# A change to a kernel

A Trainium2 kernel in Tile. Each change is traced through the code before it is run; then its result is given, and at the end why.

## The inputs

From the reference program:

~~~python
D_MODEL = 1024
BATCH = 1
SEQ = 256
DEPTH = 2
CTX_LEN = 256
GRID_W = 64
D_MIX = D_MODEL
EPS = 1e-6
F32 = jnp.float32
LRU_WIDTH = D_MIX // 4
LRU_HEADS = 4
LRU_HD = LRU_WIDTH // LRU_HEADS
CONV_W = 4
RG_C = 8.0
DA_WIDTH = D_MIX // 4
DA_HEADS = 4
DA_VD = DA_WIDTH // DA_HEADS
DA_QD = DA_VD // 2
ROPE_THETA = 10000.0
Q_BLOCK = 128
SG_WIDTH = D_MIX // 4
SG_HEADS = 4
SG_HD = SG_WIDTH // SG_HEADS
SG_CHUNK = 128
HG_WIDTH = D_MIX // 4
HG_HEADS = 4
HG_HD = HG_WIDTH // HG_HEADS
HG_CHUNK = 64
N_EXPERTS = 16
N_GROUPS = 4
EXP_PER_GROUP = N_EXPERTS // N_GROUPS
TOP_K = 2
D_EXPERT = 512
IN_COLS = 2 * LRU_WIDTH + 3 * DA_WIDTH + 2 * SG_WIDTH + 5 * HG_WIDTH
SPLITS = (2 * LRU_WIDTH, 2 * LRU_WIDTH + 3 * DA_WIDTH, 2 * LRU_WIDTH + 3 * DA_WIDTH + 2 * SG_WIDTH)
kernel_name = 'hybrid_parallel_heads_diffusion_block'
~~~

The reference program's inputs, by name, type and shape:

~~~text
x: float32 [1, 256, 1024]
c: float32 [1, 1024]
ctx: float32 [1, 256, 1024]
c_ctx: float32 [1024]
w_ada: float32 [2, 1024, 6144]
b_ada: float32 [2, 6144]
norm1_g: float32 [2, 1024]
norm2_g: float32 [2, 1024]
w_in: float32 [2, 1024, 3072]
w_out: float32 [2, 1024, 1024]
lru_conv_w: float32 [2, 4, 256]
lru_conv_b: float32 [2, 256]
lru_wr: float32 [2, 2, 4, 64, 64]
lru_br: float32 [2, 2, 256]
lru_wi: float32 [2, 2, 4, 64, 64]
lru_bi: float32 [2, 2, 256]
lru_lam: float32 [2, 2, 256]
da_lam: float32 [2, 4, 32]
da_subln_g: float32 [2, 64]
sg_norm_g: float32 [2, 256]
sg_w: float32 [2, 4, 128, 128]
sg_b: float32 [2, 4, 128]
hg_lb: float32 [2, 2, 256]
hg_norm_g: float32 [2, 256]
router_w: float32 [1024, 16]
router_b: float32 [16]
moe_w1: float32 [2, 16, 1024, 512]
moe_w3: float32 [2, 16, 1024, 512]
moe_w2: float32 [2, 16, 512, 1024]
final_norm_g: float32 [1024]
~~~

## The kernel

This version passes the check below. Parts that the changes do not touch are left out, as marked.

~~~python
# ... lines 1 to 4 stand in the diff
import concourse.tile as tile
from concourse import mybir
F32 = mybir.dt.float32
F32R = mybir.dt.float32r
BF16 = mybir.dt.bfloat16
I32 = mybir.dt.int32
U8 = mybir.dt.uint8
AF = mybir.ActivationFunctionType
ALU = mybir.AluOpType
AX = mybir.AxisListType
P = 128
D = 1024
KB = D // P
L = 2
NE = 16
# ... lines 20 to 32 stand in the diff
    for h in range(4):
        hgf += list(range(_C0["ffw"] + 64 * h, _C0["ffw"] + 64 * h + 64))
# ... lines 35 to 43 stand in the diff
    o = 0
    for name, n in [("c", 8), ("cc", 8), ("lb", 8)]:
        PRM[name] = (o, n)
# ... lines 47 to 72 left out
def _constants():
# ... lines 74 to 98 left out
    pt = np.zeros((P, 4, 3))
# ... lines 100 to 103 left out
    mk = np.zeros((P, 7, 2, 64), np.float32)
    s = np.arange(P)
    for lev in range(7):
# ... lines 107 to 113 left out
def _kblk(w, cols):
    n = w.shape[0] // P
    return np.ascontiguousarray(w[:, cols].reshape(n, P, len(cols)).transpose(1, 0, 2)).reshape(P, n * len(cols))
def pack(i):
# ... lines 118 to 121 left out
    a["wada"] = np.ascontiguousarray(i["w_ada"])
    a["bada"] = np.ascontiguousarray(i["b_ada"])
    win = np.zeros((L, 12, P, 2048), f)
    wout = np.zeros((L, 4, P, 2048), f)
    for l in range(L):
        j = 0
        for _, kind, cols in _win_groups():
            if kind == "F":
                win[l, j] = _kblk(i["w_in"][l], cols)
                j += 1
            else:
                win[l, j] = _kblk(i["w_in"][l][:512], cols)
                win[l, j + 1] = _kblk(i["w_in"][l][512:], cols)
                j += 2
        for n in range(2):
            for kh in range(2):
                wout[l, 2 * n + kh] = _kblk(i["w_out"][l][512 * kh:512 * kh + 512], range(512 * n, 512 * n + 512))
# ... lines 139 to 169 left out
    lw = np.zeros((L, 2, P, 2, 2, P), f)
    for ri, n in enumerate(("lru_wr", "lru_wi")):
        w = i[n]
        for h in range(4):
            b, s = h // 2, (h % 2) * 64
            lw[:, b, s:s + 64, :, ri, s:s + 64] = w[:, :, h].transpose(0, 2, 1, 3)
    a["lruw"] = lw.reshape(L, 2, P, 512)
# ... lines 177 to 183 stand in the diff
    return a
class Kern:
    def __init__(self, tc, I, out, ctx, dbg=None):
        self.tc, self.nc, self.I, self.out, self.dbgd = tc, tc.nc, I, out, dbg
        pool = lambda n, b, **k: ctx.enter_context(tc.tile_pool(name=n, bufs=b, **k))
        self.cp = pool("const", 1)
        self.rawp = pool("raw", NRAW)
# ... lines 191 to 199 left out
    def nm(self, s):
        self.uid += 1
        return f"{s}_{self.uid}"
    def dbg(self, name, ap):
        if self.dbgd is not None and name in self.dbgd:
            self.nc.sync.dma_start(self.dbgd[name], ap)
    def psmm(self):
        return self.mmp.tile([P, 512], F32, tag="mm", name=self.nm("mm"))
    def pstp(self):
        return self.tpp.tile([P, 512], F32, tag="tp", name=self.nm("tp"))
    def pspp(self):
        return self.ppp.tile([P, 2, 512], F32, tag="pp", name=self.nm("pp"))
    def pg(self, tag, *shape, dt=F32):
        return self.pgp.tile([P, *shape], dt, tag=tag, name=self.nm(tag), bufs=BUFS[self.scope][tag])
    def act(self, tag, dt):
        return self.ac.tile([P, 512], dt, tag=tag, name=self.nm(tag))
    def hilo(self):
        return self.act("ah", F32R), self.act("al", F32R)
    @contextmanager
# ... lines 219 to 234 stand in the diff
        return t
    def split(self, ap, n=1024):
        nc = self.nc
        hi = self.hip.tile([P, n], F32R, tag="hi", name=self.nm("hi"))
        lo = self.lop.tile([P, n], F32R, tag="lo", name=self.nm("lo"))
        nc.scalar.copy(hi, ap)
        nc.vector.tensor_tensor(lo, ap, hi.bitcast(F32), op=ALU.subtract)
        return hi, lo
    def splitx(self, hi, lo, src, hi_eng="act"):
# ... lines 244 to 248 left out
        nc.vector.tensor_tensor(lo, src, hi.bitcast(F32), op=ALU.subtract)
    def mm3(self, out, Lh, Ll, Rh, Rl, first, last):
        nc = self.nc
        nc.tensor.matmul(out, lhsT=Lh, rhs=Rh, start=first, stop=False)
        nc.tensor.matmul(out, lhsT=Lh, rhs=Rl, start=False, stop=False)
        nc.tensor.matmul(out, lhsT=Ll, rhs=Rh, start=False, stop=last)
    def rsqrt(self, ms, n, tag):
        nc = self.nc
        t = self.s([P, n], tag + "t", I32)
        nc.vector.tensor_scalar(t, ms.bitcast(I32), 1, None, op0=ALU.logical_shift_right)
        y = self.s([P, n], tag + "y", I32)
        nc.vector.tensor_scalar(y, t, -1.0, float(0x5F3759DF), op0=ALU.mult, op1=ALU.add)
# ... lines 261 to 267 stand in the diff
            y2 = self.s([P, n], tag + "z")
            nc.vector.scalar_tensor_tensor(y2, u, 1.5, y, op0=ALU.add, op1=ALU.mult)
            y = y2
        return y
    def rstd(self, ssq, n, dim, tag):
        ms = self.s([P, n], tag + "ms")
        self.nc.vector.tensor_scalar(ms, ssq, 1.0 / dim, EPS, op0=ALU.mult, op1=ALU.add)
        return self.rsqrt(ms, n, tag)
    def setup(self):
        nc, I, cp = self.nc, self.I, self.cp
        self.prm = cp.tile([P, NPRM], F32, name="prm")
        nc.scalar.dma_start(self.prm, I["prm"])
        self.cst = cp.tile([P, NCST], F32, name="cst")
        nc.scalar.dma_start(self.cst, I["cst"])
        self.mk = cp.tile([P, 7, 2, 64], U8, name="mk")
# ... lines 283 to 289 stand in the diff
        nc.gpsimd.tensor_copy(self.ub, self.C("U"))
        self.ones_b = cp.tile([P, P], BF16, name="ones_b")
        nc.gpsimd.memset(self.ones_b, 1.0)
        self.iota_b = cp.tile([P, P], BF16, name="iota_b")
        nc.gpsimd.tensor_copy(self.iota_b, self.C("iota"))
# ... lines 295 to 354 left out
        self.h2d = [self.dr.tile([512 - 256 * l, D], F32, name=f"h2d{l}") for l in range(L)]
        self.ybd = [self.dr.tile([1024 - 512 * l, D], F32, name=f"ybd{l}") for l in range(L)]
        self.x2d = [self.dr.tile([512 - 256 * l, D], F32, name=f"x2d{l}") for l in range(L)]
        self.x1d = self.dr.tile([256, D], F32, name="x1d")
# ... lines 359 to 361 left out
    def C(self, n):
# ... lines 363 to 366 left out
        return self.prm[:, o:o + w]
    def R(self, n):
        o, w = ROW[n]
# ... lines 370 to 391 stand in the diff
            for part, dst in ((0, sh), (1, a1)):
                for jj in range(2):
                    nc.vector.tensor_copy(dst[:, jj * 4:jj * 4 + 4, :], v[:, 2 * part + jj, :, 0:2])
            g = self.Pm(("g1", l))[:, :, None].to_broadcast([P, KB, 2])
            nc.vector.scalar_tensor_tensor(a1, a1, 1.0, g, op0=ALU.add, op1=ALU.mult)
            self.sh1[l], self.A1[l] = sh, a1
        else:
# ... lines 399 to 405 stand in the diff
        self.nc.scalar.dma_start(t, m.to_broadcast([P, D]))
        return t
    def bcrow(self, src):
        t = self.pg("bc", D)
        self.nc.scalar.dma_start(t, bass.AP(tensor=src.tensor, offset=src.offset, ap=[[0, P], [1, D]]))
        return t
# ... lines 412 to 415 left out
    def ln1(self, l, xt):
        nc = self.nc
        ssq = self.s([P, 4], "ssq")
        xs = []
# ... lines 420 to 426 left out
        self.hhi, self.hlo = [], []
        for k in range(KB):
            pt = self.pstp()
            for i in range(4):
                nc.tensor.transpose(pt[:, i * P:(i + 1) * P], xs[i][:, k * P:(k + 1) * P], self.ident)
            full = self.pg("full", 512)
            for c in range(2):
                sl = slice(256, 512) if c == 0 else slice(0, 256)
                nc.scalar.activation(full[:, sl], pt[:, sl], AF.Identity, bias=self.sh1[l][:, k, c:c + 1],
                                     scale=self.A1[l][:, k, c:c + 1])
            hi, lo = self.hilo()
            self.splitx(hi, lo, full, "dve")
# ... lines 439 to 445 stand in the diff
            if kind == "F":
                raw = self.load(I["win"][l, j])
                j += 1
                ps = [self.psmm() for _ in range(2)]
                for h in range(2):
                    hi, lo = self.split(raw[:, h * 1024:(h + 1) * 1024])
                    for b in range(2):
                        for kk in range(4):
                            k = 4 * h + kk
                            c = slice(kk * 256 + b * P, kk * 256 + b * P + P)
                            self.mm3(ps[b], hi[:, c], lo[:, c], self.hhi[k], self.hlo[k], k == 0, k == KB - 1)
                for b in range(2):
                    getattr(self, "on_" + name)(l, b, ps[b])
            else:
                tiles = (0, 1, 2, 3) if (name == "iv" or l == 0) else (2, 3)
# ... lines 461 to 467 stand in the diff
            raw = self.load(src)
            parts += [self.split(raw[:, h * 1024:(h + 1) * 1024]) for h in range(2)]
        for pair in (tiles[:2], tiles[2:]):
            ps = {i: self.psmm() for i in pair}
            for q in range(4):
                hi, lo = parts[q]
                for i in pair:
                    for kk in range(2):
                        k = 2 * q + kk
                        c = slice(kk * 512, kk * 512 + 512)
                        t = slice((i - t0) * P, (i - t0 + 1) * P)
                        self.mm3(ps[i], xh[k][:, t], xl[k][:, t], hi[:, c], lo[:, c], k == 0, k == KB - 1)
            for i in pair:
                done(i, ps[i])
    def otiles(self, l):
        return (0, 1, 2, 3) if l == 0 else (2, 3)
    def on_hf0(self, l, b, ps):
        if b == 0:
            self.hf, self.ho = {}, {}
        self.hgate(l, b, ps)
# ... lines 488 to 495 left out
    def on_hq(self, l, b, ps):
# ... lines 497 to 499 left out
        for hh in range(2):
            q = self.hq[2 * b + hh] = self.pg("hq", 512)
            for w in range(2):
                nc.scalar.activation(q[w * 64:w * 64 + 64, :], ps[hh * 64:hh * 64 + 64, :], AF.Copy, scale=0.125)
    def on_iv(self, l, i, ps):
        if i == 0:
# ... lines 506 to 517 stand in the diff
        no = len(ot)
        hs = slice(h * 64, h * 64 + 64)
        cols = lambda i: slice(i * P, (i + 1) * P)
        f, B = self.hf[h], self.hq[h]
        A = self.pg("hA", 512)
        nc.vector.tensor_scalar(A, f, -1.0, 1.0, op0=ALU.mult, op1=ALU.add)
        acc = self.pg("hacc", no, P)
        idb = self.ident[:, None, :].to_broadcast([P, no, P])
        ps = self.pstp()
# ... lines 527 to 529 left out
        nc.vector.tensor_tensor(B, B, f, op=ALU.mult)
# ... lines 531 to 534 left out
        T = f
        for lev in range(7):
            m = 1 << lev
            pp = self.pspp()
            for n, i in enumerate(ot):
                c = cols(i)
                o = slice(n * 64, n * 64 + 64)
                qf = B[0:64, c].rearrange("p (b w m) -> p w b m", w=2, m=m)[:, 1]
# ... lines 543 to 563 stand in the diff
            nc.tensor.transpose(pp[:, 0, o], A[0:64, cols(i)], self.ident[0:64, 0:64])
            nc.tensor.transpose(pp[:, 1, o], B[64:128, cols(i)], self.ident[64:128, 64:128])
        kr = self.pg("hkr", 4, P)
        for w in range(2):
            nc.scalar.copy(kr[:, :, w * 64:w * 64 + 64], pp[:, w, 0:256].rearrange("p (i d) -> p i d", d=64))
# ... lines 569 to 572 left out
        SS = self.pg("hS", 2, 4, 64)
        nc.gpsimd.memset(SS, 0.0)
        for w, rows, order in ((0, slice(0, 64), (0, 1, 2, 3)), (1, slice(64, 128), (1, 0, 3, 2))):
            S = SS[:, w]
# ... lines 577 to 586 left out
        ob = self.ho[h] = self.pg("ob", no * 64)
        nc.scalar.copy(ob, po[:, :no * 64])
    def on_gs(self, l, i, ps):
# ... lines 590 to 592 left out
        gv = self.gv[i] = self.pg("gv", 2, 256)
# ... lines 594 to 596 left out
        nc.vector.tensor_tensor(sg, sg, self.R(("gn", l)), op=ALU.mult)
        vs = self.pg("sv", 2, 256)
        v, scr = vs[:, 0], vs[:, 1]
        nc.scalar.activation(v, ps[:, 256:512], AF.Gelu_apprx_tanh)
        ssq = self.s([P, 1], "svq")
# ... lines 602 to 612 stand in the diff
            ssq = self.s([P, 2, no], "hoq")
            for hh in range(2):
                ob = self.ho[2 * hp + hh].rearrange("p (a d) -> p a d", d=64)
                nc.scalar.activation(scr[:, hh * no * 64:(hh + 1) * no * 64], self.ho[2 * hp + hh], AF.Square)
            nc.vector.reduce_sum(ssq.rearrange("p h a -> p (h a)"), scr.rearrange("p (a d) -> p a d", d=64), axis=AX.X)
            r = self.rstd(ssq.rearrange("p h a -> p (h a)"), 2 * no, 64, "ho").rearrange("p (h a) -> p h a", h=2)
            for hh in range(2):
                ob = self.ho[2 * hp + hh].rearrange("p (a d) -> p a d", d=64)
                nc.vector.tensor_tensor(ov[:, hh], ob, r[:, hh, :, None].to_broadcast([P, no, 64]), op=ALU.mult)
            pt = self.pstp()
            for n, i in enumerate(ot):
                on = o[:, n * P:(n + 1) * P]
                nc.vector.tensor_tensor(on, on, self.gv[i][:, 0, hp * P:(hp + 1) * P], op=ALU.mult)
                nc.tensor.transpose(pt[:, n * P:(n + 1) * P], on, self.ident)
            nc.scalar.copy(self.put_y(l, 6 + hp), pt[:, :no * P])
    def put_y(self, l, k):
        y = self.yf[k] = self.act("yf", F32)
        return y[:, :512 if l == 0 else 256]
# ... lines 631 to 649 left out
    def end_q(self, l):
        nc = self.nc
        sc = 32 ** -0.5
        ot = self.otiles(l)
        yb = [self.put_y(l, 2 + b) for b in range(2)]
        g = self.R(("dag", l))[:, None, :].to_broadcast([P, 4, 64])
        for a, i in enumerate(ot):
            nk = 512 if i >= 2 else 256
            o = self.pg("ao", 256)
            for h in range(4):
# ... lines 660 to 679 left out
                pt = self.pstp()
# ... lines 681 to 690 left out
            scr = self.pg("rp", 256)
            nc.vector.tensor_tensor(scr, o, o, op=ALU.mult)
            ssq = self.s([P, 4], "aoq")
# ... lines 694 to 698 left out
            pt = self.pstp()
            for b in range(2):
                nc.tensor.transpose(pt[:, b * P:(b + 1) * P], o[:, b * P:(b + 1) * P], self.ident)
            for b in range(2):
# ... lines 703 to 710 stand in the diff
        nc.gpsimd.memset(xp[:, :, 0:2], 0.0)
        nc.gpsimd.memset(xp[:, :, 258:259], 0.0)
        nc.scalar.copy(xp[:, :, 2:258], ps.rearrange("p (s t) -> p s t", s=2))
        cw, cb = self.Pm(("cw", l)), self.Pm(("cb", l))
        u = self.pg("lu", 2, 256)
        nc.vector.tensor_scalar(u, xp[:, :, 0:256], cw[:, b:b + 1], cb[:, b:b + 1], op0=ALU.mult, op1=ALU.add)
# ... lines 717 to 723 stand in the diff
            g = self.pg("X1", 2, 512)
            o = 2 * d + b
            for ri, bn in enumerate(("br", "bi")):
                nc.tensor.matmul(pp[:, ri], lhsT=lw[:, d * 2 + ri, :], rhs=u, start=True, stop=True)
                nc.scalar.activation(g[:, ri], pp[:, ri], AF.Sigmoid, bias=self.Pm((bn, l))[:, o:o + 1])
# ... lines 729 to 741 left out
            for sl in (slice(0, 256), slice(256, 512)):
                nc.vector.tensor_tensor_scan(rev(h[:, sl]), rev(a[:, sl]), rev(iu[:, sl]), init, op0=ALU.mult, op1=ALU.add)
                last = sl.stop - 1 if d == 0 else sl.start
# ... lines 745 to 759 stand in the diff
        if b == 0:
            self.sgw = self.pg("sgw", 4, P)
            nc.gpsimd.dma_start(self.sgw.rearrange("p a b -> p (a b)"), self.I["sgw"][l])
# ... lines 763 to 770 stand in the diff
            for hh in range(2):
                h = 2 * b + hh
                nc.tensor.matmul(pv[hh * 64:hh * 64 + 64, a * P:(a + 1) * P], lhsT=self.gv[i][:, 1, h * 64:h * 64 + 64],
                                 rhs=self.sgw[:, h, :], start=True, stop=True, skip_group_check=True,
                                 tile_position=(0, hh * 64))
# ... lines 776 to 782 stand in the diff
        w = len(ot) * P
        gt = {c: self.bcast(l, 2, c) for c in ((1, 0) if l == 0 else (0,))}
        yh, yl = [], []
        for k in range(KB):
            self.dbg(f"y{l}_{k}", self.yf[k][:, :w])
            hi, lo = self.hilo()
            self.splitx(hi[:, :w], lo[:, :w], self.yf[k][:, :w])
# ... lines 790 to 845 stand in the diff
        v4 = lambda t: t.rearrange("p (a e) -> p a e", e=16)
        bc = lambda t, n: t[:, :, None].to_broadcast([P, NT, n])
        f = lambda shape, tag, dt=F32: self.sx(shape, "r" + tag, dt)
        tt = nc.vector.tensor_tensor
        m = f([P, NT], "m")
        nc.vector.reduce_max(m, v4(lg), axis=AX.X)
        tt(v4(lg), v4(lg), bc(m, 16), op=ALU.subtract)
        sc = f([P, n16], "sc")
        nc.scalar.activation(sc, lg, AF.Exp)
        nc.vector.reduce_sum(m, v4(sc), axis=AX.X)
        nc.vector.reciprocal(m, m)
        tt(v4(sc), v4(sc), bc(m, 16), op=ALU.mult)
# ... lines 858 to 861 left out
        gs, b1, b2 = f([P, NT * 4], "gs"), f([P, NT * 4], "b1"), f([P, NT * 4], "b2")
# ... lines 863 to 866 left out
        tt(gs, gs, b1, op=ALU.add)
        g4 = lambda t: t.rearrange("p (a e) -> p a e", e=4)
# ... lines 869 to 878 left out
        _, og = onehot(gs, g4, 4, "w4", "g")
# ... lines 880 to 895 left out
        pp = self.pstp()
# ... lines 897 to 906 left out
        tt(v4(G), v4(oh1), bc(t1, 16), op=ALU.mult)
        tt(v4(G2), v4(oh2), bc(t2, 16), op=ALU.mult)
# ... lines 909 to 915 left out
        pt = self.C("pt").rearrange("p (a e) -> p a e", e=3)
# ... lines 917 to 940 left out
        self.dbg(f"posm{l}", posm)
        self.dbg(f"G{l}", oh1)
        self.dbg(f"cnt{l}", cnt)
# ... lines 944 to 959 stand in the diff
    def expert_slots(self, l, e0):
        nc = self.nc
        NT, posm, Rt = self.rt["NT"], self.rt["posm"], self.rt["R"]
        ps = self.pstp()
        for j in range(4):
            e = e0 + j
            for a in range(NT):
# ... lines 967 to 973 stand in the diff
        nc = self.nc
        tt = nc.vector.tensor_tensor
        rt = self.rt
        NT = rt["NT"]
        f = lambda shape, tag, dt=F32: self.sx(shape, "x" + tag, dt)
        sel, t = f([P, 16], "sel"), f([P, 16], "t")
        nc.vector.tensor_scalar(sel, rt["exc"], float(j), None, op0=ALU.is_le)
        nc.vector.tensor_scalar(t, rt["inc"], float(j), None, op0=ALU.is_gt)
        tt(sel, sel, t, op=ALU.mult)
        se, sb = f([P, 1], "se"), f([P, 1], "sb")
        tt(t, sel, self.C("e16"), op=ALU.mult)
        nc.vector.reduce_sum(se, t, axis=AX.X)
        sei = f([P, 1], "sei", I32)
        nc.vector.tensor_copy(sei, se)
        nc.vector.tensor_scalar(t, rt["exc"], -128.0, 128.0 * (j + 1), op0=ALU.mult, op1=ALU.add)
        tt(t, t, sel, op=ALU.mult)
        nc.vector.reduce_sum(sb, t, axis=AX.X)
        px = f([P, NT], "px")
        t2 = f([P, NT, 16], "t2")
        selb = sel[:, None, :].to_broadcast([P, NT, 16])
        tt(t2, rt["pos1"].rearrange("p (a e) -> p a e", e=16), selb, op=ALU.mult)
        nc.vector.reduce_sum(px, t2, axis=AX.X)
        nc.vector.tensor_scalar(px, px, sb, -1.0, op0=ALU.subtract, op1=ALU.add)
        Rx = f([P, NT, 8], "R", BF16)
        Rf = f([P, NT, 8], "Rf")
        R4 = rt["R"].rearrange("p (a e) c -> p a e c", e=16)
        for c in range(8):
            tt(t2, R4[:, :, :, c], selb, op=ALU.mult)
            nc.vector.reduce_sum(Rf[:, :, c], t2, axis=AX.X)
        nc.vector.tensor_copy(Rx, Rf)
        ps = self.pstp()
        for a in range(NT):
# ... lines 1006 to 1038 stand in the diff
    def expert(self, l, wsrc, src, dst, g):
        nc, tc = self.nc, self.tc
        NT = self.rt["NT"]
        xg = self.xgs[self.gi % 3]
        self.gi += 1
# ... lines 1044 to 1048 left out
        for b in range(2):
            pt = self.pstp()
            for k in range(4):
                nc.tensor.transpose(pt[:, k * P:(k + 1) * P], xg[:, (4 * b + k) * P:(4 * b + k + 1) * P], self.ident)
            hi, lo = self.hilo()
            self.splitx(hi, lo, pt)
            th.append(hi)
            tl.append(lo)
# ... lines 1057 to 1063 stand in the diff
                        k = c * 4 + hf * 2 + kk
                        t = slice((k % 4) * P, (k % 4) * P + P)
                        r = slice(kk * 512, kk * 512 + 512)
                        self.mm3(ph[:, w], th[k // 4][:, t], tl[k // 4][:, t], hi[:, r], lo[:, r], k == 0, k == KB - 1)
        s1 = self.pg("s1", 512)
        nc.scalar.activation(s1, ph[:, 0], AF.Silu)
        nc.vector.tensor_tensor(s1, s1, ph[:, 1], op=ALU.mult)
        pt = self.pstp()
        for k in range(4):
            nc.tensor.transpose(pt[:, k * P:(k + 1) * P], s1[:, k * P:(k + 1) * P], self.ident)
        eh, el = self.hilo()
# ... lines 1075 to 1081 stand in the diff
                for kk in range(2):
                    k = hf * 2 + kk
                    t = slice(k * P, k * P + P)
                    r = slice(kk * 512, kk * 512 + 512)
# ... lines 1086 to 1092 left out
    def combine(self, l):
        nc = self.nc
        ot = self.otiles(l)
        gt = {c: self.bcast(l, 5, c) for c in ((1, 0) if l == 0 else (0,))}
        xt = {}
# ... lines 1098 to 1111 left out
    def final(self, xt):
        nc = self.nc
        fg = self.bcrow(self.I["fg"])
        ssq = self.s([P, 4], "ssq")
        for a in range(2):
            scr = self.pg("xs", D)
# ... lines 1118 to 1123 left out
    def run(self):
        self.setup()
        with self.scoped("C"):
            xt = {i: self.xload(i, self.I["tok"]) for i in range(4)}
# ... lines 1128 to 1150 stand in the diff
                else:
                    self.final(xt)
def build(tc, I, out, dbg=None):
    with ExitStack() as ctx:
        Kern(tc, I, out, ctx, dbg).run()
def kernel(**inputs):
# ... lines 1157 to 1159 left out
    arrays, I = {}, {}
    for name, a in pack(inputs).items():
        arrays[f"in_{name}_dram"] = a
        I[name] = nc.dram_tensor(f"in_{name}_dram", a.shape, mybir.dt.from_np(a.dtype), kind="ExternalInput").ap()
# ... lines 1164 to 1168 left out
~~~

## The check

Each version is built for the chip and then run in the instruction-level simulator with its race detector on. The run must end, and the outputs must be finite and agree with the reference within bounds. A version can fail by a data race, a semaphore race, a deadlock, NaN or inf, wrong values, a read of memory that it has not written, or a refusal by the build. The simulator fills memory that was never written with NaN and refuses most reads of bytes that still belong to an earlier tile. Tile gives a tile its slot at its first write; tiles of one tag take their slots in the order in which the code first writes them, while other ready work may be reordered; a deadlock over slots is found when the kernel is built. The race detector takes semaphore waits and drains, with what follows from them, as order. Queue order serves between TensorE's matmuls and transposes, except in the row-tile case below; on another engine it does not order a compute instruction's write after an earlier compute instruction's read, whatever the distance. It also counts as data races, when nothing orders them, two engines on one PSUM bank and 32-partition quadrant, reads included; two matmuls from different row tiles of one tiling mode into one bank and quadrant; and two Pool instructions in which different Q7 cores both read or both write the same 16 partitions, the cores being counted from each operand's start partition. A wait on an engine's compute instruction covers its earlier compute instructions. Most reads of SBUF or PSUM bytes last written under another tensor's name are refused, padding included.

## Change 1, to the kernel above

~~~diff
--- before.py
+++ after.py
@@ -1,4 +1,5 @@
 import math
+from itertools import chain
 from contextlib import ExitStack, contextmanager
 import numpy as np
 import concourse.bass as bass
@@ -20,13 +21,16 @@
 EPS = 1e-6
 BIG = 8192.0
 BUFS = dict(
-    M=dict(hf=2, hq=4, hA=2, hacc=2, hT=1, hkr=1, hS=1, vi=4, ob=4, gv=4, sv=1, kq=4, ao=2, X1=2, X2=2, rp=1, lw=1,
-           xp=1, lu=1, sgw=1, sgb=1, md=1),
-    E=dict(bc=4, x=4, xs=1, tmp=2),
-    X=dict(xg=3, s1=2, y=2, raw2=7),
-    C=dict(mk=1, bc=2, x=4, y=2, xs=4, full=2, md=2),
+    M0=dict(hf=4, hq=4, hA=2, hacc=2, hT=1, hkr=1, hS=1, vi=4, ob=2, gv=4, sv=1, kq=4, ao=2, X1=2, X2=2, rp=1, lw=1,
+            xp=1, lu=1, lh=1, sgw=1, sgb=1, md=1),
+    M1=dict(hf=4, hq=4, hA=2, hacc=2, hT=1, hkr=1, hS=1, vi=4, ob=2, gv=2, sv=1, kq=4, ao=2, X1=2, X2=2, rp=1, lw=1,
+            xp=1, lu=1, lh=1, sgw=1, sgb=1, md=1, hx=1),
+    R=dict(raw2=5),
+    E=dict(bc=3, x=4, xs=1, tmp=2, hT=4, md=1),
+    X=dict(xg=3, s1=2, y=2, raw3=2),
+    C=dict(mk=1, bc=2, x=4, y=2, xs=4, full=2, md=1),
 )
-NRAW = 3
+NRAW = 2
 _C0 = dict(xa=0, ga=256, q=512, k=768, av=1024, u=1280, sv=1536, hq=1792, ffw=2048, fbw=2304, hi=2560, hg=2816)
 def _win_groups():
     hgf = []
@@ -35,9 +39,9 @@
         hgf += list(range(_C0["fbw"] + 64 * h, _C0["fbw"] + 64 * h + 64))
     r = lambda n: list(range(_C0[n], _C0[n] + 256))
     return [
-        ("hf0", "F", hgf[:256]), ("hq", "F", r("hq")), ("iv", "T", r("hi") + r("av")),
-        ("xa", "F", r("xa")), ("ga", "F", r("ga")), ("hf1", "F", hgf[256:]),
-        ("k", "F", r("k")), ("q", "F", r("q")), ("gs", "T", r("hg") + r("sv")), ("u", "F", r("u")),
+        ("hf0", "F", hgf[:256]), ("hq", "F", r("hq")), ("hf1", "F", hgf[256:]), ("iv", "T", r("hi") + r("av")),
+        ("gs", "T", r("hg") + r("sv")), ("k", "F", r("k")), ("q", "F", r("q")),
+        ("ga", "F", r("ga")), ("xa", "F", r("xa")), ("u", "F", r("u")),
     ]
 PRM = {}
 def _prm_layout():
@@ -177,7 +181,9 @@
     a["sgw"] = np.ascontiguousarray(i["sg_w"].transpose(0, 3, 1, 2)).reshape(L, P, 512)
     sb = i["sg_b"].reshape(L, 2, 2, P).transpose(0, 2, 1, 3)
     a["sgb"] = np.ascontiguousarray(np.broadcast_to(sb[:, :, None], (L, 2, 64, 2, P))).reshape(L, P, 256)
-    a["rw"] = _kblk(i["router_w"], range(16))
+    a["rw"] = np.zeros((P, 8, 32), f)
+    a["rw"][:, :, :16] = _kblk(i["router_w"], range(16)).reshape(P, 8, 16)
+    a["rw"] = a["rw"].reshape(P, 256)
     a["g2"] = np.ascontiguousarray(i["norm2_g"])
     a["fg"] = np.ascontiguousarray(i["final_norm_g"])
     a["cst"], a["mk"] = _constants()
@@ -219,16 +225,22 @@
     def scoped(self, name):
         with self.tc.tile_pool(name=self.nm(name), bufs=1) as p:
             self.pgp, self.scope = p, name
-            yield
+            yield p
     def s(self, shape, tag, dt=F32, bufs=None):
         return self.sp.tile(shape, dt, tag=tag, name=self.nm(tag), **({"bufs": bufs} if bufs else {}))
     def sx(self, shape, tag, dt=F32, bufs=1):
         return self.pgp.tile(shape, dt, tag=tag, name=self.nm(tag), bufs=bufs)
-    def load(self, src):
-        if self.scope == "X":
+    def load(self, src, experts=False):
+        if experts:
             self.wi += 1
-        if self.scope == "X" and self.wi % (NRAW + BUFS["X"]["raw2"]) >= NRAW:
-            t = self.pg("raw2", 2048)
+            n2, n3 = BUFS["R"]["raw2"], BUFS["X"]["raw3"]
+            r = self.wi % (n2 + n3 + NRAW)
+            if r < n2:
+                t = self.rp.tile([P, 2048], F32, tag="raw2", name=self.nm("raw"), bufs=n2)
+            elif r < n2 + n3:
+                t = self.pg("raw3", 2048)
+            else:
+                t = self.rawp.tile([P, 2048], F32, tag="raw", name=self.nm("raw"))
         else:
             t = self.rawp.tile([P, 2048], F32, tag="raw", name=self.nm("raw"))
         self.nc.sync.dma_start(t, src)
@@ -261,7 +273,7 @@
         y = y.bitcast(F32)
         h = self.s([P, n], tag + "h")
         nc.vector.tensor_scalar(h, ms, -0.5, None, op0=ALU.mult)
-        for it in range(4):
+        for it in range(3):
             u = self.s([P, n], tag + "u")
             nc.vector.tensor_tensor(u, y, y, op=ALU.mult)
             nc.vector.tensor_tensor(u, u, h, op=ALU.mult)
@@ -283,7 +295,7 @@
         self.row = cp.tile([P, NROW], F32, name="row")
         r = I["row"]
         nc.gpsimd.dma_start(self.row, bass.AP(tensor=r.tensor, offset=r.offset, ap=[[0, P], [1, NROW]]))
-        self.rw = cp.tile([P, KB, NE], F32, name="rw")
+        self.rw = cp.tile([P, KB, 32], F32, name="rw")
         nc.gpsimd.dma_start(self.rw.rearrange("p a b -> p (a b)"), I["rw"])
         self.ident = self.C("ident")
         self.ub = cp.tile([P, P], BF16, name="ub")
@@ -370,22 +382,23 @@
         return self.row[:, o:o + w]
     def ada(self, l, cg):
         nc, I = self.nc, self.I
-        bt = self.pg("md", 512)
-        for j in range(4):
-            c0 = cg * 2048 + j * 512
-            nc.gpsimd.dma_start(bt[32 * j:32 * j + 32, :], I["bada"][l:l + 1, c0:c0 + 512].to_broadcast([32, 512]))
         ps = self.psmm()
         for k in range(KB):
             w = self.load(I["wada"][l, k * P:(k + 1) * P, cg * 2048:(cg + 1) * 2048])
             for j in range(4):
                 nc.tensor.matmul(ps[32 * j:32 * j + 32, :], lhsT=self.cT[:, k, :], rhs=w[:, j * 512:(j + 1) * 512],
                                  start=(k == 0), stop=(k == KB - 1), skip_group_check=True, tile_position=(0, 32 * j))
-        md = bt
-        nc.vector.tensor_tensor(md, ps, bt, op=ALU.add)
+            if k < KB - 1:
+                yield
+        bt = self.pg("md", 512)
+        for j in range(4):
+            c0 = cg * 2048 + j * 512
+            nc.gpsimd.dma_start(bt[32 * j:32 * j + 32, :], I["bada"][l:l + 1, c0:c0 + 512].to_broadcast([32, 512]))
+        nc.vector.tensor_tensor(bt, ps, bt, op=ALU.add)
         if cg == 0:
             pt = self.pstp()
             for b in range(4):
-                nc.tensor.transpose(pt[:, b * P:(b + 1) * P], md[:, b * P:(b + 1) * P], self.ident)
+                nc.tensor.transpose(pt[:, b * P:(b + 1) * P], bt[:, b * P:(b + 1) * P], self.ident)
             v = pt.rearrange("p (b q c) -> p q b c", b=4, c=32)
             sh = self.cp.tile([P, KB, 2], F32, name=f"sh1_{l}")
             a1 = self.cp.tile([P, KB, 2], F32, name=f"a1_{l}")
@@ -399,7 +412,8 @@
             for c in range(2):
                 for j in range(4):
                     nc.gpsimd.dma_start(self.modd[l][c:c + 1, cg * 2048 + j * 512:cg * 2048 + (j + 1) * 512],
-                                        md[32 * j + c:32 * j + c + 1, :])
+                                        bt[32 * j + c:32 * j + c + 1, :])
+        yield
     def bcast(self, l, part, c):
         t = self.pg("bc", D)
         m = self.modd[l][c:c + 1, part * D:(part + 1) * D]
@@ -439,7 +453,7 @@
             self.hhi.append(hi)
             self.hlo.append(lo)
             self.dbg(f"h{l}_{k}", full)
-    def win(self, l):
+    def win(self, l, fill):
         nc, I = self.nc, self.I
         j = 0
         for name, kind, cols in _win_groups():
@@ -461,7 +475,11 @@
                 self.gemm_t([I["win"][l, j], I["win"][l, j + 1]], self.hhi, self.hlo, tiles, 0,
                             lambda i, ps: getattr(self, "on_" + name)(l, i, ps))
                 j += 2
+            for _ in range(len(cols) // 128):
+                next(fill, None)
             getattr(self, "end_" + name, lambda l: None)(l)
+        for _ in fill:
+            pass
     def gemm_t(self, srcs, xh, xl, tiles, t0, done):
         parts = []
         for src in srcs:
@@ -506,12 +524,16 @@
             self.vi = {}
         t = self.vi[i] = self.pg("vi", 512)
         self.nc.scalar.copy(t, ps)
-    def end_iv(self, l):
+    def end_hf1(self, l):
+        self.hst = [self.hgrn(l, h) for h in range(2)]
+    def end_gs(self, l):
         for h in range(2):
-            self.hgrn(l, h)
-    def end_hf1(self, l):
+            self.hgrn_state(l, h, *self.hst[h])
+            if h == 1:
+                self.hgrn_out(l, 0)
         for h in range(2, 4):
-            self.hgrn(l, h)
+            self.hgrn_state(l, h, *self.hgrn(l, h))
+        self.hgrn_out(l, 1)
     def hgrn(self, l, h):
         nc = self.nc
         ot = self.otiles(l)
@@ -543,21 +565,27 @@
                 qb = A[64:128, c].rearrange("p (b w m) -> p w b m", w=2, m=m)[:, 0]
                 nc.tensor.matmul(pp[:, 0, o], lhsT=A[0:64, c], rhs=qf, start=True, stop=True)
                 nc.tensor.matmul(pp[:, 1, o], lhsT=B[64:128, c], rhs=qb, start=True, stop=True)
-            for w in range(2):
-                for n in range(no):
-                    dst = acc[:, n, :].rearrange("p (b w m) -> p w b m", w=2, m=m)[:, 1 - w]
-                    nc.vector.copy_predicated(dst, self.mk[:, lev, w, :].rearrange("p (b m) -> p b m", m=m),
-                                              pp[:, w, n * 64:n * 64 + 64].rearrange("p (b m) -> p b m", m=m))
             nblk = 512 // (2 * m)
             T3 = T.rearrange("p (b w) -> p b w", w=2)
             Av = A.rearrange("p (b w m) -> p b w m", w=2, m=m)
             Bv = B.rearrange("p (b w m) -> p b w m", w=2, m=m)
             nc.vector.tensor_tensor(Av[:, :, 0], Av[:, :, 0], T3[:, :, 1:2].to_broadcast([P, nblk, m]), op=ALU.mult)
             nc.vector.tensor_tensor(Bv[:, :, 1], Bv[:, :, 1], T3[:, :, 0:1].to_broadcast([P, nblk, m]), op=ALU.mult)
+            for w in range(2):
+                dst = acc.rearrange("p n (b w m) -> p w n b m", w=2, m=m)[:, 1 - w]
+                msk = self.mk[:, lev, w, :].rearrange("p (b m) -> p b m", m=m)[:, None].to_broadcast([P, no, 64 // m, m])
+                nc.vector.copy_predicated(dst, msk, pp[:, w, :no * 64].rearrange("p (n b m) -> p n b m", n=no, m=m))
             T2 = TT[:, to:to + nblk]
             to += nblk
             nc.vector.tensor_tensor(T2, T3[:, :, 0], T3[:, :, 1], op=ALU.mult)
             T = T2
+        return A, B, acc, T
+    def hgrn_state(self, l, h, A, B, acc, T):
+        nc = self.nc
+        ot = self.otiles(l)
+        no = len(ot)
+        hs = slice(h * 64, h * 64 + 64)
+        cols = lambda i: slice(i * P, (i + 1) * P)
         pp = self.pspp()
         for i in range(4):
             o = slice(i * 64, i * 64 + 64)
@@ -602,11 +630,11 @@
         nc.scalar.activation(scr, v, AF.Square, accum_out=ssq)
         r = self.rstd(ssq, 1, 256, "sv")
         nc.vector.scalar_tensor_tensor(vn, v, r, self.R(("sgg", l)), op0=ALU.mult, op1=ALU.mult)
-    def end_gs(self, l):
+    def hgrn_out(self, l, hp):
         nc = self.nc
         ot = self.otiles(l)
         no = len(ot)
-        for hp in range(2):
+        if True:
             sc = self.pg("X2", 2, 512)
             o, scr = sc[:, 0, :no * P], sc[:, 1, :no * P]
             ov = o.rearrange("p (a h d) -> p h a d", h=2, d=64)
@@ -703,8 +731,6 @@
                 nc.scalar.copy(yb[b][:, a * P:(a + 1) * P], pt[:, b * P:(b + 1) * P])
     def on_xa(self, l, b, ps):
         nc = self.nc
-        if b == 0:
-            self.lh = []
         lw = self.pg("lw", 4, P)
         nc.gpsimd.dma_start(lw.rearrange("p a b -> p (a b)"), self.I["lruw"][l, b])
         xp = self.pg("xp", 2, 259)
@@ -717,7 +743,7 @@
         for j in range(1, 4):
             nc.vector.scalar_tensor_tensor(u, xp[:, :, j:j + 256], cw[:, 2 * j + b:2 * j + b + 1], u, op0=ALU.mult, op1=ALU.add)
         u = u.rearrange("p s t -> p (s t)")
-        hs = self.act("yf", F32)
+        hs = self.pg("lh", 512)
         o0 = self.otiles(l)[0] * P
         for d in range(2):
             pp = self.pspp()
@@ -745,15 +771,11 @@
                 init = h[:, last:last + 1]
             if d == 1:
                 nc.vector.tensor_tensor(hs[:, o0:], hs[:, o0:], h[:, o0:], op=ALU.add)
-        self.lh.append(hs)
+        y = self.yf[b][:, :512 - o0]
+        nc.vector.tensor_tensor(y, y, hs[:, o0:], op=ALU.mult)
     def on_ga(self, l, b, ps):
-        nc = self.nc
         o0 = self.otiles(l)[0] * P
-        g = self.pg("X2", 2, 512)[:, 0]
-        nc.scalar.activation(g[:, o0:], ps[:, o0:], AF.Gelu_apprx_tanh)
-        y = self.lh[b][:, o0:]
-        nc.vector.tensor_tensor(y, y, g[:, o0:], op=ALU.mult)
-        self.yf[b] = y
+        self.nc.scalar.activation(self.put_y(l, b), ps[:, o0:], AF.Gelu_apprx_tanh)
     def on_u(self, l, b, ps):
         nc = self.nc
         ot = self.otiles(l)
@@ -763,8 +785,7 @@
             self.sgb = self.pg("sgb", 2, P)
             nc.gpsimd.dma_start(self.sgb.rearrange("p a b -> p (a b)"), self.I["sgb"][l])
         o0, n = ot[0] * P, len(ot) * P
-        ut = self.pg("X2", 2, 512)
-        u, t = ut[:, 0, :n], ut[:, 1, :n]
+        u, t = self.put_y(l, 4 + b), self.pg("X2", 2, 512)[:, 1, :n]
         nc.scalar.activation(u, ps[:, o0:], AF.Gelu_apprx_tanh)
         pv = self.pstp()
         for a, i in enumerate(ot):
@@ -776,7 +797,7 @@
         bb = self.sgb[:, b:b + 1, :].to_broadcast([P, len(ot), P])
         q = lambda v: v.rearrange("p (a q) -> p a q", q=P)
         nc.vector.tensor_tensor(q(t), q(pv[:, :n]), bb, op=ALU.add)
-        nc.vector.tensor_tensor(self.put_y(l, 4 + b), t, u, op=ALU.mult)
+        nc.vector.tensor_tensor(u, t, u, op=ALU.mult)
     def wout(self, l, xsrc):
         nc, I = self.nc, self.I
         ot = self.otiles(l)
@@ -790,56 +811,60 @@
             yh.append(hi)
             yl.append(lo)
         xt = {i: self.xload(a if l else i, xsrc) for a, i in enumerate(ot)}
+        self.lg = self.s([P, len(ot), 16], "lgt", bufs=1)
         for n in range(2):
             cs = slice(n * 512, n * 512 + 512)
             def done(i, ps):
                 tmp = self.pg("tmp", 512)
                 nc.vector.tensor_tensor(tmp, ps, gt[1 if i < 2 else 0][:, cs], op=ALU.mult)
                 nc.vector.tensor_tensor(xt[i][:, cs], xt[i][:, cs], tmp, op=ALU.add)
+                if n == 1:
+                    nc.scalar.dma_start(self.x2d[l][(i - ot[0]) * P:(i - ot[0] + 1) * P, :], xt[i])
+                    self.dbg(f"xm{l}_{i}", xt[i])
+                    if i % 2 == 1:
+                        self.ln2(l, xt, i - 1)
             self.gemm_t([I["wout"][l, 2 * n], I["wout"][l, 2 * n + 1]], yh, yl, ot, ot[0], done)
-        for a, i in enumerate(ot):
-            nc.scalar.dma_start(self.x2d[l][a * P:(a + 1) * P, :], xt[i])
-            self.dbg(f"xm{l}_{i}", xt[i])
-        return xt
-    def ln2(self, l, xt):
+    def ln2(self, l, xt, i0):
         nc, I = self.nc, self.I
-        ot = self.otiles(l)
-        NT = len(ot)
-        ssq = self.s([P, 4], "ssq")
-        for a, i in enumerate(ot):
+        a0 = i0 - self.otiles(l)[0]
+        cc = 1 if i0 < 2 else 0
+        ssq = self.s([P, 2], "ssq")
+        for a in range(2):
             scr = self.pg("xs", D)
-            nc.scalar.activation(scr, xt[i], AF.Square, accum_out=ssq[:, a:a + 1])
-        r = self.rstd(ssq[:, :NT], NT, D, "ln")
-        for cc in ((1, 0) if l == 0 else (0,)):
-            g2 = self.bcrow(I["g2"][l])
-            a2 = self.bcast(l, 4, cc)
-            nc.vector.scalar_tensor_tensor(a2, a2, 1.0, g2, op0=ALU.add, op1=ALU.mult)
-            sh = self.bcast(l, 3, cc)
-            for a, i in enumerate(ot):
-                if (i < 2) != (cc == 1):
-                    continue
-                h = xt[i]
-                nc.vector.scalar_tensor_tensor(h, h, r[:, a:a + 1], a2, op0=ALU.mult, op1=ALU.mult)
-                nc.vector.tensor_tensor(h, h, sh, op=ALU.add)
-                nc.gpsimd.dma_start(self.h2d[l][a * P:(a + 1) * P, :], h)
-        pl = self.psmm()
-        hT = []
-        for k in range(KB):
+            nc.scalar.activation(scr, xt[i0 + a], AF.Square, accum_out=ssq[:, a:a + 1])
+        r = self.rstd(ssq, 2, D, "ln")
+        g2 = self.bcrow(I["g2"][l])
+        a2 = self.bcast(l, 4, cc)
+        nc.vector.scalar_tensor_tensor(a2, a2, 1.0, g2, op0=ALU.add, op1=ALU.mult)
+        sh = self.bcast(l, 3, cc)
+        for a in range(2):
+            h = xt[i0 + a]
+            nc.vector.scalar_tensor_tensor(h, h, r[:, a:a + 1], a2, op0=ALU.mult, op1=ALU.mult)
+            nc.vector.tensor_tensor(h, h, sh, op=ALU.add)
+            nc.gpsimd.dma_start(self.h2d[l][(a0 + a) * P:(a0 + a + 1) * P, :], h)
+        pl = self.pspp()[:, 0]
+        for k2 in range(4):
             pt = self.pstp()
-            for a, i in enumerate(ot):
-                nc.tensor.transpose(pt[:, a * P:(a + 1) * P], xt[i][:, k * P:(k + 1) * P], self.ident)
-            t = self.act("yf", F32)
-            nc.scalar.copy(t[:, :NT * P], pt[:, :NT * P])
-            hT.append(t)
-        for a in range(NT):
-            for k in range(KB):
-                nc.tensor.matmul(pl[:, a * 16:a * 16 + 16], lhsT=hT[k][:, a * P:(a + 1) * P], rhs=self.rw[:, k, :],
-                                 start=(k == 0), stop=(k == KB - 1))
-        lg = self.s([P, 64], "lgt", bufs=1)
-        nc.vector.tensor_tensor(lg[:, :NT * 16].rearrange("p (a e) -> p a e", e=16),
-                                pl[:, :NT * 16].rearrange("p (a e) -> p a e", e=16),
-                                self.R("rb")[:, None, :].to_broadcast([P, NT, 16]), op=ALU.add)
-        self.lg = lg[:, :NT * 16]
+            for kk in range(2):
+                for a in range(2):
+                    k = 2 * k2 + kk
+                    nc.tensor.transpose(pt[:, kk * 256 + a * P:kk * 256 + (a + 1) * P], xt[i0 + a][:, k * P:(k + 1) * P],
+                                        self.ident)
+            t = self.pg("hT", 512)
+            nc.scalar.copy(t, pt)
+            for kk in range(2):
+                k = 2 * k2 + kk
+                j = k % 4
+                nc.tensor.matmul(pl[32 * j:32 * j + 32, 0:256], lhsT=self.rw[:, k, :], rhs=t[:, kk * 256:kk * 256 + 256],
+                                 start=(k < 4), stop=(k >= 4), skip_group_check=True, tile_position=(0, 32 * j))
+        t = self.pg("hT", 512)
+        nc.scalar.copy(t[:, 0:256], pl[:, 0:256])
+        pt = self.pstp()
+        for a in range(2):
+            nc.tensor.transpose(pt[:, a * P:(a + 1) * P], t[:, a * P:(a + 1) * P], self.ident)
+        lg = self.lg[:, a0:a0 + 2, :]
+        nc.vector.reduce_sum(lg, pt[:, 0:256].rearrange("p (a j e) -> p a e j", a=2, e=32)[:, :, 0:16, :], axis=AX.X)
+        nc.vector.tensor_tensor(lg, lg, self.R("rb")[:, None, :].to_broadcast([P, 2, 16]), op=ALU.add)
     def route(self, l, NT, lg):
         nc = self.nc
         n16 = NT * 16
@@ -944,16 +969,16 @@
     def slots(self, S, n):
         nc = self.nc
         tt = nc.vector.tensor_tensor
-        a = self.sx([P, n], "sla", bufs=2)
+        a = self.sx([P, n], "sla", bufs=3)
         nc.vector.scalar_tensor_tensor(a, S[:, :, 1], 128.0, S[:, :, 0], op0=ALU.mult, op1=ALU.add)
-        b = self.sx([P, n], "slb", bufs=2)
+        b = self.sx([P, n], "slb", bufs=3)
         nc.vector.tensor_scalar(b, S[:, :, 2], -BIG, BIG, op0=ALU.mult, op1=ALU.add)
         tt(a, a, b, op=ALU.add)
-        src = self.sx([P, n], "sls", I32, bufs=2)
+        src = self.sx([P, n], "sls", I32, bufs=3)
         nc.vector.tensor_copy(src, a)
-        dst = self.sx([P, n], "sld", I32, bufs=2)
+        dst = self.sx([P, n], "sld", I32, bufs=3)
         nc.vector.scalar_tensor_tensor(dst, S[:, :, 3], float(self.rt["NT"] * P), a, op0=ALU.mult, op1=ALU.add)
-        g = self.sx([P, n], "slg", bufs=2)
+        g = self.sx([P, n], "slg", bufs=3)
         tt(g, S[:, :, 4], S[:, :, 5], op=ALU.add)
         tt(g, g, S[:, :, 6], op=ALU.add)
         return src, dst, g
@@ -967,7 +992,7 @@
                 oh = self.sx([P, P], "oh", BF16, bufs=4)
                 nc.vector.tensor_scalar(oh, self.iota_b, posm[:, a * 16 + e:a * 16 + e + 1], None, op0=ALU.is_equal)
                 nc.tensor.matmul(ps[:, j * 8:j * 8 + 8], lhsT=oh, rhs=Rt[:, a * 16 + e, :], start=(a == 0), stop=(a == NT - 1))
-        S = self.sx([P, 4, 8], "S", bufs=2)
+        S = self.sx([P, 4, 8], "S", bufs=3)
         nc.vector.tensor_copy(S, ps[:, 0:32].rearrange("p (a b) -> p a b", b=8))
         return self.slots(S, 4)
     def extra_slots(self, l, j):
@@ -1006,33 +1031,37 @@
             oh = self.sx([P, P], "oh", BF16, bufs=4)
             nc.vector.tensor_scalar(oh, self.iota_b, px[:, a:a + 1], None, op0=ALU.is_equal)
             nc.tensor.matmul(ps[:, 0:8], lhsT=oh, rhs=Rx[:, a, :], start=(a == 0), stop=(a == NT - 1))
-        S = self.sx([P, 4, 8], "S", bufs=2)
+        S = self.sx([P, 4, 8], "S", bufs=3)
         nc.vector.tensor_copy(S[:, 0:1, :], ps[:, 0:8].rearrange("p (a b) -> p a b", b=8))
         src, dst, g = self.slots(S[:, 0:1, :], 1)
         return sei, src, dst, g
     def moe(self, l):
         nc, tc = self.nc, self.tc
-        self.gi = self.wi = 0
+        self.gi = 0
         self.xgs = [self.pg("xg", D) for j in range(3)]
         for t in self.xgs:
             nc.gpsimd.memset(t, 0.0)
         self.scats = []
+        sl = {0: self.expert_slots(l, 0)}
+        j0 = 1 if l == 0 else 0
         for e in range(NE):
-            if e % 4 == 0:
-                src, dst, g = self.expert_slots(l, e)
-            j = e % 4
+            g4, j = divmod(e, 4)
+            if j == 0 and e + 4 < NE:
+                sl[g4 + 1] = self.expert_slots(l, e + 4)
+            if e == 12 and j0:
+                xs = self.extra_slots(l, 0)
+            src, dst, g = sl[g4]
             self.expert(l, lambda c, e=e: self.I["wmoe"][(l * NE + e) * 6 + c], src[:, j:j + 1], dst[:, j:j + 1], g[:, j:j + 1])
         nmax = 7 if l == 0 else 3
-        j0 = 1 if l == 0 else 0
         if j0:
-            self.extra(l, 0)
+            self.extra(l, 0, xs)
         nx = nc.values_load(self.rt["nx"][0:1, 0:1], min_val=0, max_val=nmax)
         with tc.If(nx > j0):
             for j in range(j0, nmax):
                 self.extra(l, j)
-    def extra(self, l, j):
-        nc = self.nc
-        sei, src, dst, g = self.extra_slots(l, j)
+    def extra(self, l, j, xs=None):
+        nc = self.nc
+        sei, src, dst, g = xs or self.extra_slots(l, j)
         ev = nc.values_load(sei[0:1, 0:1], min_val=0, max_val=NE - 1, engines=[mybir.EngineType.SP])
         wm = self.I["wmoe"][l * NE * 6:(l + 1) * NE * 6].rearrange("(e c) p n -> e c p n", c=6)
         self.expert(l, lambda c: wm[bass.ds(ev, 1), c].rearrange("o p n -> (o p) n"), src, dst, g)
@@ -1057,7 +1086,7 @@
         ph = self.pspp()
         for w in range(2):
             for c in range(2):
-                raw = self.load(wsrc(2 * w + c))
+                raw = self.load(wsrc(2 * w + c), True)
                 for hf in range(2):
                     hi, lo = self.split(raw[:, hf * 1024:(hf + 1) * 1024])
                     for kk in range(2):
@@ -1075,7 +1104,7 @@
         self.splitx(eh, el, pt)
         y = self.pg("y", D)
         for n in range(2):
-            raw = self.load(wsrc(4 + n))
+            raw = self.load(wsrc(4 + n), True)
             ps = self.psmm()
             for hf in range(2):
                 hi, lo = self.split(raw[:, hf * 1024:(hf + 1) * 1024])
@@ -1128,23 +1157,25 @@
             mk = self.pg("mk", 896)
             self.nc.gpsimd.dma_start(mk, self.I["mk"])
             self.nc.gpsimd.tensor_copy(self.mk.rearrange("p a b c -> p (a b c)"), mk)
-            self.ada(0, 0)
+            for _ in self.ada(0, 0):
+                pass
             self.ln1(0, xt)
         for l in range(L):
             self.yf = {}
-            with self.scoped("M"):
-                self.win(l)
-                self.ada(l, 1)
-                self.ada(l, 2)
-            with self.scoped("E"):
-                xt = self.wout(l, self.I["tok"] if l == 0 else self.x1d)
-                self.ln2(l, xt)
-            with self.scoped("X"):
-                self.route(l, len(self.otiles(l)), self.lg)
-                self.moe(l)
+            with self.scoped(f"M{l}"):
+                self.win(l, chain(self.ada(l, 1), self.ada(l, 2)) if l == 0 else iter(()))
+            self.wi = 0
+            with self.scoped("R") as self.rp:
+                with self.scoped("E"):
+                    self.wout(l, self.I["tok"] if l == 0 else self.x1d)
+                    if l == 0:
+                        for cg in range(3):
+                            for _ in self.ada(1, cg):
+                                pass
+                with self.scoped("X"):
+                    self.route(l, len(self.otiles(l)), self.lg.rearrange("p a e -> p (a e)"))
+                    self.moe(l)
             with self.scoped("C"):
-                if l == 0:
-                    self.ada(1, 0)
                 xt = self.combine(l)
                 if l == 0:
                     self.ln1(1, xt)
~~~

### Trace

1. The diff in order.
- BUFS is split into M0, M1, R, E, X and C: `hf=4`, `ob=2`, `lh=1`, `bc=3`, E's `hT=4`, `raw2=5`, `raw3=2`. `hA=2, hacc=2, hT=1, hkr=1, hS=1` stay. NRAW goes 3 to 2.
- The win groups are reordered: hf0, hq, hf1, iv, gs, k, q, ga, xa, u.
- `rw` is padded to 32 columns per k.
- `scoped` yields its pool; `load` rotates over three pools; rsqrt does 3 iterations.
- `ada` becomes a generator, pulled inside `win`.
- `hgrn` is cut into `hgrn` and `hgrn_state`; copy_predicated is merged and moved; `hgrn_out` replaces the old `end_gs`.
- xa, ga and u reuse the yf tiles.
- `wout` and `ln2` are merged; the router matmul uses four column tiles.
- Expert slots are made one group early, with bufs 3; `run` nests E and X in R.

2. Router padding. Host: zeros `(P, 8, 32)`, the first 16 columns filled, flattened to 256. Device: `[P, KB, 32]`, also 256 per partition, all written by one DMA. `lhsT=self.rw[:, k, :]` gives 32 output rows at `32*j`.

3. Router PSUM. For k=0..3, j=0..3 with start; for k=4..7, the same j without start, with stop. Is one group's bit clear destructive to another's? The Trainium skill's PSUM page says the trn2 clear covers the bank on the quadrants written, and each j owns one quadrant. Row tile 0 serves every matmul, so no row tiles mix. All 128 partitions by 256 columns are written before `nc.scalar.copy(t[:, 0:256], pl[:, 0:256])`. After the transpose, element a*128 + 32*j + e matches `"p (a j e) -> p a e j"` with e=32; columns 0:16 are summed over j. Closed.

4. E-scope `bc=3`. For l=0, gt[1] and gt[0] take two slots. In the n=1 pass, done(1) calls `ln2(l, xt, 0)`: g2 takes the third. a2 needs a slot: gt[1]'s last reader is done(1), already traced before, so that slot frees. sh needs one: g2's last reader is the a2 product, so it frees. gt[0] is held until done(3). The second ln2 finds a2 and sh finishing and follows likewise. No cycle.

5. `ada` as filler. `bt` is created after the eight k steps, with `self.pg` resolved then, in M0, where md=1; the two generators use it in succession. The groups pull 2 for F and 4 for T, and the final `for _ in fill` would drain any rest. modd[0] is thus written before `bcast(l, 2, c)` reads it. One mm PSUM tile stays open across the groups beside two accumulators; the mm pool's count is in lines 191 to 199, which are left out. No finding can rest on that.

6. Weight pools. r runs over 5+2+2=9; r=0..4 use R's `raw2`, 5 and 6 X's `raw3`, 7 and 8 rawp. Tags and pools stay distinct, and `self.rp` is set before `expert` runs. Closed.

7. xa and ga. ga now precedes xa: `put_y(l, b)` writes yf[b] through the Gelu, and xa later multiplies in place over `[:, :512 - o0]`, equal to 512 or 256. `lh=1`: head block 0's hs ends its use at that product. `on_u` writes u into yf[4+b] and then multiplies by t in place, elementwise. Closed.

8. copy_predicated. dst `"p n (b w m) -> p w n b m"` at 1-w has shape [P, no, 64/m, m]; mask and source have the same shape. At m=1 that is [P, no, 64, 1], at m=64 [P, no, 1, 64]. acc does not feed A or B, so moving it past the products changes no value.

9. The hgrn split. Old order per head: levels, then state, so head 0's T was finished before head 1's code. New `end_hf1`: `self.hst = [self.hgrn(l, h) for h in range(2)]`, while both states are traced in `end_gs`, after iv and gs. What must live for two heads? A: hA=2. acc: hacc=2. B is hq, 4. f is hf, 4. T: `T2 = TT[:, to:to + nblk]`, `T = T2`, returned and passed to `hgrn_state(self, l, h, A, B, acc, T)`. nblk runs 256, 128, ..., 4, total 508, so T at the end is four columns of TT.

10. Which tag has TT? Its allocation is in lines 531 to 534, left out. The M tags with an h prefix are hf, hq, hA, hacc, hT, hkr and hS; all but hT have printed allocations or uses, and TT is the one hgrn tile without one. So TT is taken as `hT`, with one slot in both M0 and M1. T's read in the state code (569 to 572 or 577 to 586) is not printed, yet it is a parameter there and carries the four per-tile decays.

11. Can head 1 proceed? Head 0's TT holds slot 0 until state(0) reads T. Head 1, level 0: pp written, A and B multiplied by f, then `nc.vector.tensor_tensor(T2, ...)` is the first write of the second hT tile and waits for slot 0. Level 1: pp can be written, since A and B had level 0's product; the products at level 1 read TT, hence wait. Level 2: the pp matmuls read those products, hence wait.

12. Could state(0) simply be scheduled first? It is not data dependent on head 1. But its first PSUM tile is `pp = self.pspp()`, of tag pp, and tiles of one tag are first written in code order. Head 1's pp tiles for levels 2 to 6 come before it. So state(0)'s transposes into pp wait for head 1's level 2 pp, which waits for TT(1), which waits for state(0)'s read of T. `kr` comes from that pp, and the state update comes after it. The cycle closes on any pp count, because order alone blocks it.

13. Remaining places. `ob=2`: hgrn_out(0) is called after state(1), before heads 2 and 3 write theirs. For heads 2 and 3, hgrn and state alternate, so one hT slot suffices there. Slots with bufs 3: groups g4 and g4+1 plus the extra make three at e=12, where no new group is made (16 < 16 is false), so only group 3 and the extra are live. Closed.

14. Weighing. Bank, shape and ordering checks close. The one standing fault is two live T tiles against `hT=1`, with the pp order making it a cycle on every schedule. The reserve lies in the unprinted allocation of TT. The forecast is a slot deadlock reported when the kernel is built.

Verdict before the run: it deadlocks (chance of passing: 25 in 100).

### Result

The version deadlocked.

~~~text
DeadlockException: Deadlock detected!
Tile hS_251_1393 (needed by I-1394, InstMemset from kernel.py::602) is waiting for a slot of tag 'hS' of pool 'M0_89' (bufs=1); all of that tag's slots are held by hS_245_1353.
Tile lw_573_2710 (needed by I-2711, InstDMACopy from kernel.py::735) is waiting for a slot of tag 'lw' of pool 'M0_89' (bufs=1); all of that tag's slots are held by lw_563_2664.
Tile xp_574_2712 (needed by I-2713, InstMemset from kernel.py::737) is waiting for a slot of tag 'xp' of pool 'M0_89' (bufs=1); all of that tag's slots are held by xp_564_2666.
Tile hT_140_798 (needed by I-812, InstTensorTensor from kernel.py::580) is waiting for a slot of tag 'hT' of pool 'M0_89' (bufs=1); all of that tag's slots are held by hT_129_687.
Tile hA_268_1457 (needed by I-1458, InstTensorScalarPtr from kernel.py::545) is waiting for a slot of tag 'hA' of pool 'M0_89' (bufs=2); all of that tag's slots are held by hA_126_675, hA_137_786.
Tile mm_557_2606 (needed by I-2612, InstMatmult from kernel.py::264) is waiting for a slot of tag 'mm' of pool 'mm' (bufs=2); all of that tag's slots are held by mm_548_2542, mm_549_2543.
Tile hi_624_2902 (needed by I-2904, InstTensorCopy from kernel.py::252) is waiting for a slot of tag 'hi' of pool 'hi' (bufs=4); all of that tag's slots are held by hi_559_2608, hi_561_2636, hi_586_2760, hi_588_2788.
Tile raw_641_3032 (needed by I-3033, InstDMACopy from kernel.py::246) is waiting for a slot of tag 'raw' of pool 'raw' (bufs=2); all of that tag's slots are held by raw_623_2900, raw_628_2910.
If the tiles on a line above must be live at the same time, raise bufs= for their tag or give some of them another tag.
  line 1196, in kernel: with tile.TileContext(nc) as tc:
~~~

## Trying a fix

Steps 9 to 12 found it: hT_140_798, head 1's TT, needs the only `hT` slot in M0_89, held by head 0's hT_129_687. Both heads' T must stay live, so `hT=2` keeps the split; M1 has the same count and needs the same repair.

~~~diff
--- before.py
+++ after.py
@@ -22,7 +22,7 @@
 BIG = 8192.0
 BUFS = dict(
-    M0=dict(hf=4, hq=4, hA=2, hacc=2, hT=1, hkr=1, hS=1, vi=4, ob=2, gv=4, sv=1, kq=4, ao=2, X1=2, X2=2, rp=1, lw=1,
+    M0=dict(hf=4, hq=4, hA=2, hacc=2, hT=2, hkr=1, hS=1, vi=4, ob=2, gv=4, sv=1, kq=4, ao=2, X1=2, X2=2, rp=1, lw=1,
             xp=1, lu=1, lh=1, sgw=1, sgb=1, md=1),
-    M1=dict(hf=4, hq=4, hA=2, hacc=2, hT=1, hkr=1, hS=1, vi=4, ob=2, gv=2, sv=1, kq=4, ao=2, X1=2, X2=2, rp=1, lw=1,
+    M1=dict(hf=4, hq=4, hA=2, hacc=2, hT=2, hkr=1, hS=1, vi=4, ob=2, gv=2, sv=1, kq=4, ao=2, X1=2, X2=2, rp=1, lw=1,
             xp=1, lu=1, lh=1, sgw=1, sgb=1, md=1, hx=1),
     R=dict(raw2=5),
~~~

Two slots let both heads finish their levels before either state; heads 2 and 3 alternate with theirs. The other waits, on hS, hA, lw, xp, mm, hi and raw, lie behind this one. A second hT likely costs about 2 KiB per partition, while NRAW from 3 to 2 returned 8 KiB, so space should hold. The remaining risk is a later fault in E or X that the deadlock hid. Chance of passing: 80 in 100.

The patched version passed the check.

The run confirms that two `hT` slots let the version build and pass in the simulator, and that the other listed waits lay behind that tag. It was not run on a chip. The patch cures the fault for the check and keeps the split, at the price of one more slot in each of M0 and M1. The space estimate rests on the left-out TT line. The M0 and M1 lines were never tried apart, so M1's need is reasoned from the code.

## Why change 1 failed

What decides it is that tiles of one tag are first written in code order, and that a slot is free only after its tile's last use. The ordering rule is Tile's, as the check states it; the slot count is the code's. In the passing kernel each `hgrn` call ended with its state code before the next head began, so one slot was enough.

On a chip. The build stops while the instructions are being ordered, so no program exists and nothing reaches a chip.

The trace in hindsight. Steps 9 to 12 decided it. Two statements of step 10 are false. M1 also lists `hx=1`, a tag with an h prefix and no printed use, so hT was not the only such tag without one there. Nor is TT the one hgrn tile without a printed allocation: `po`, read by `nc.scalar.copy(ob, po[:, :no * 64])`, has none either. The failing scope is M0, which has no hx, so the verdict stands.

Recounted: nblk 256 down to 4 sums to 508; the rotation is 5+2+2=9; the fill pulls two for 256 columns and four for 512.

Step 10 guessed the tag of TT from left-out lines; the message confirms hT, and I-812 is an InstTensorTensor as step 11 says. Step 5 left the mm count open: the message gives bufs=2, and the patched version passed with that count, so the open `ada` tile caused no stop. The reads of T in the state code remain unprinted.

To carry over. When a per-head routine is cut in two and the first halves of several heads run before any second half, count every tile that a second half still reads against its tag's bufs. Where the slots are too few, check whether the second half that would free one must wait for the next head's work, through its data or because its first write to a shared tag is queued behind that head's writes.
